# A change to a kernel

A Trainium2 kernel in Tile for eight cores. Each change is traced through the code before it is run; then its result is given, and at the end why.

## The inputs

From the reference program:

~~~python
D_MODEL = 2048
BATCH = 1
SEQ = 256
DEPTH = 1
CHUNK = 64
PLE_DIM = 256
EPS = 1e-6
GLA_HEADS = 4
GLA_DK = D_MODEL // (2 * GLA_HEADS)
GLA_DV = D_MODEL // GLA_HEADS
GLA_LOWRANK = 16
GLA_TAU = 16.0
DN_HEADS = 16
DN_DK = D_MODEL // DN_HEADS
DN_DV = D_MODEL // DN_HEADS
DN_CONV = 4
D_FF = 4 * D_MODEL
GLA_QK = GLA_HEADS * GLA_DK
GLA_V = GLA_HEADS * GLA_DV
DN_QK = DN_HEADS * DN_DK
DN_V = DN_HEADS * DN_DV
DN_QKV = 2 * DN_QK + DN_V
IN_SPLITS = (GLA_QK, GLA_QK, GLA_V, GLA_V, GLA_LOWRANK, DN_QKV, DN_V, DN_HEADS, DN_HEADS, D_MODEL, D_MODEL)
D_IN = 2 * GLA_QK + 2 * GLA_V + GLA_LOWRANK + DN_QKV + DN_V + 2 * DN_HEADS + 2 * D_MODEL
kernel_name = "hybrid_gla_gated_deltanet_block"
_first_inputs = setup_float32
~~~

The reference program's inputs, by name, type and shape, before any split over the cores:

~~~text
x: bfloat16 [1, 256, 2048]
p: bfloat16 [1, 1, 256, 256]
g_mix: bfloat16 [1, 2048]
w_in: bfloat16 [1, 2048, 18480]
gla_w2: bfloat16 [1, 16, 1024]
gla_b: bfloat16 [1, 1024]
gla_norm: bfloat16 [1, 512]
dn_conv: bfloat16 [1, 4, 6144]
dn_a_log: bfloat16 [1, 16]
dn_dt_bias: bfloat16 [1, 16]
dn_norm: bfloat16 [1, 128]
w_out: bfloat16 [1, 2048, 2048]
g_mlp: bfloat16 [1, 2048]
w_up: bfloat16 [1, 2048, 8192]
w_down: bfloat16 [1, 8192, 2048]
g_ple: bfloat16 [1, 2048]
w_ple_gate: bfloat16 [1, 2048, 2048]
w_ple_proj: bfloat16 [1, 256, 2048]
g_final: bfloat16 [2048]
~~~

## The kernel

This version passes the check below.

~~~python
import numpy as np
import concourse.bass as bass
from concourse import mybir
A = mybir.AluOpType
AF = mybir.ActivationFunctionType
F32 = mybir.dt.float32
F16 = mybir.dt.float16
BF = mybir.dt.bfloat16
AX = ("core_a", "core_b", "hbm")
PAIR = ("core_a", "core_b")
GROUPS = [list(range(8))]
EPS = 1e-6
LIM = 40.0
C_GQ, C_GK, C_GV, C_GG, C_LR = 0, 1024, 2048, 4096, 6144
C_DQ, C_DZ, C_DA, C_DB, C_GA, C_GB = 6160, 12304, 14352, 14368, 14384, 16432
def input_shard_spec():
    return {
        "w_out": (None, None, AX),
        "w_up": (None, None, AX),
        "w_down": (None, AX, None),
        "w_ple_gate": (None, None, AX),
        "w_ple_proj": (None, None, AX),
        "g_mlp": (None, AX),
        "g_ple": (None, AX),
        "g_final": (AX,),
        "dn_a_log": (None, AX),
        "dn_dt_bias": (None, AX),
        "gla_w2": (None, None, PAIR),
        "gla_b": (None, PAIR),
    }
def _const_table():
    j = np.arange(128)[:, None]
    i = np.arange(128)[None, :]
    one = np.ones((128, 128), np.float32)
    parts = [
        (i >= j).astype(np.float32), one,
        -(i > j).astype(np.float32), -one,
        (i // 16 == j // 16).astype(np.float32),
        ((i // 32 == j // 32) & (i // 16 != j // 16)).astype(np.float32),
        ((i // 64 == j // 64) & (i // 32 != j // 32)).astype(np.float32),
        (i // 64 != j // 64).astype(np.float32),
    ]
    return np.concatenate(parts, axis=1).astype(np.float16)
def kernel(tc, ins, outs):
    nc = tc.nc
    with tc.sbuf_pool(name="keep", bufs=1) as keep, tc.sbuf_pool(name="work", bufs=2) as work, \
            tc.sbuf_pool(name="wts", bufs=8) as wts, tc.sbuf_pool(name="bigs", bufs=3) as bigs, \
            tc.psum_pool(name="pacc", bufs=4) as pacc, tc.psum_pool(name="psm", bufs=4) as psm:
        _body(tc, nc, ins, outs, keep, work, wts, bigs, pacc, psm)
def _body(tc, nc, ins, outs, keep, work, wts, bigs, pacc, psm):
    V, S, G, T = nc.vector, nc.scalar, nc.gpsimd, nc.tensor
    def kt(shape, dt, name):
        return keep.tile(shape, dt, name=name)
    def wt(shape, dt, tag, bufs=None):
        return work.tile(shape, dt, name=tag, tag=tag, bufs=bufs)
    def wslot(shape):
        return wts.tile(shape, BF, name="w", tag="w")
    def big(shape, dt):
        return bigs.tile(shape, dt, name="big", tag="big")
    def m2(shape, dt):
        return keep.tile(shape, dt, name="m2", tag="m2", bufs=6)
    def pa(shape=(128, 2, 256), dt=F32):
        return pacc.tile(list(shape), dt, name="acc", tag="acc")
    def ps(shape, dt=F32):
        return psm.tile(list(shape), dt, name="sm", tag="sm")
    S.preload_act_table_set("natural_log_exp_and_others")
    gall = [kt([8, 128], F32, f"gall{b}") for b in range(2)]
    landa = [kt([128, 8, 256], BF, f"landa{b}") for b in range(2)]
    landb = [kt([128, 8, 256], BF, f"landb{b}") for b in range(2)]
    mall = [t[:].bitcast(F16) for t in landa]
    yr = fall = landa
    a2 = a3 = landb
    s2 = [kt([8, 128], F32, f"s2{b}") for b in range(2)]
    s3 = [kt([8, 128], F32, f"s3{b}") for b in range(2)]
    fsa = [kt([128, 8, 1], F32, f"fsa{b}") for b in range(2)]
    outs_all = [t[:] for l in (gall, landa, landb, s2, s3, fsa) for t in l]
    ctx = tc.collective(replica_groups=GROUPS, shared_outs=outs_all, sems=12)
    cc = ctx.__enter__()
    sem_i = iter(cc.sems)
    def send(*items, **kw):
        sem = next(sem_i)
        tot = 0
        for dst, src, pat, kind in items:
            tot += cc.remote_dma_broadcast_einops(dst[:], src, remote_sem=sem, **{kind: pat})
        return lambda: cc.wait_inc(sem, tot, acquire=[i[0][:] for i in items])
    x = ins["x"][0]
    xs = big([128, 2, 2048], BF)
    for b in range(2):
        nc.sync.dma_start(out=xs[:, b, :], in_=x[b * 128:(b + 1) * 128, :])
    grow = kt([16, 128], BF, "grow")
    S.dma_start(out=grow[:], in_=ins["g_mix"][0].rearrange("(k p) -> k p", p=128))
    pid = nc.sync.partition_id()
    gpid = nc.gpsimd.partition_id()
    vpid = nc.vector.partition_id()
    id32 = kt([128, 128], F32, "id32")
    G.memset(id32[:], 0.0)
    G.affine_select(out=id32[:], in_=id32[:], compare_op=A.not_equal, fill=1.0, base=0, pattern=[[-1, 128]], channel_multiplier=1)
    id16 = kt([128, 128], F16, "id16")
    V.tensor_copy(id16[:], id32[:])
    idb = kt([128, 128], BF, "idb")
    V.tensor_copy(idb[:], id32[:])
    w_in = ins["w_in"][0]
    wtile = {}
    def wrows(ap):
        return ap.rearrange("(k p) c -> p k c", p=128)
    def load_w(name, base, hd=False):
        t = wslot([128, 16, 256])
        off = (pid // 2) * 256 + base if hd else pid * 256 + base
        nc.sync.dma_start(out=t[:], in_=wrows(w_in[:, bass.ds(off, 256)]))
        wtile[name] = t
    load_w("dk", C_DQ + 2048)
    wsm = kt([128, 16, 48], BF, "wsm")
    nc.sync.dma_start(out=wsm[:, :, 0:16], in_=wrows(w_in[:, C_LR:C_LR + 16]))
    nc.sync.dma_start(out=wsm[:, :, 16:48], in_=wrows(w_in[:, C_DA:C_DA + 32]))
    load_w("gk", C_GK, True)
    ctab = nc.inline_tensor(_const_table())
    c16 = kt([128, 1024], F16, "c16")
    nc.sync.dma_start(out=c16[:], in_=ctab[:, :])
    load_w("gq", C_GQ, True)
    load_w("gv", C_GV)
    load_w("dv", C_DQ + 4096)
    load_w("dq", C_DQ)
    load_w("gb", C_GB)
    load_w("z", C_DZ)
    load_w("gg", C_GG)
    load_w("ga", C_GA)
    dtb = kt([128, 2], BF, "dtb")
    G.dma_start(out=dtb[:], in_=ins["dn_dt_bias"][0:1, :].to_broadcast([128, 2]))
    alog = kt([128, 2], BF, "alog")
    G.dma_start(out=alog[:], in_=ins["dn_a_log"][0:1, :].to_broadcast([128, 2]))
    crow = kt([12, 256], BF, "crow")
    for part in (1, 2, 0):
        G.dma_start(out=crow[part * 4:part * 4 + 4, :],
                    in_=ins["dn_conv"][0][:, bass.ds(gpid * 256 + part * 2048, 256)])
    w2 = kt([16, 256], BF, "w2")
    G.dma_start(out=w2[:], in_=ins["gla_w2"][0])
    vrow = kt([9, 128], BF, "vrow")
    G.dma_start(out=vrow[0:2, :], in_=ins["g_mlp"][0].rearrange("(k p) -> k p", p=128))
    G.dma_start(out=vrow[2:4, :], in_=ins["g_ple"][0].rearrange("(k p) -> k p", p=128))
    G.dma_start(out=vrow[4:6, :], in_=ins["gla_b"][0].rearrange("(k p) -> k p", p=128))
    G.dma_start(out=vrow[6:8, :],
                in_=ins["gla_norm"][0:1, bass.ds((gpid % 2) * 256, 256)].rearrange("a (k p) -> (a k) p", p=128))
    G.dma_start(out=vrow[8:9, :], in_=ins["dn_norm"][0:1, :])
    seltab = nc.inline_tensor(np.array([[1.0 if r // 2 == c // 2 else 0.0 for r in range(8)] for c in range(8)], np.float32), name="seltab")
    selc = kt([8, 1], F32, "selc")
    G.dma_start(out=selc[:], in_=seltab[bass.ds(gpid, 1), :].rearrange("a b -> b a"))
    nrm = kt([128, 640], BF, "nrm")
    G.dma_start(out=nrm[:, 0:512], in_=ins["gla_norm"][0:1, :].to_broadcast([128, 512]))
    G.dma_start(out=nrm[:, 512:640], in_=ins["dn_norm"][0:1, :].to_broadcast([128, 128]))
    xo = kt([128, 2, 256], BF, "xo")
    G.dma_start(out=xo[:], in_=x[:, bass.ds(gpid * 256, 256)].rearrange("(b p) c -> p b c", p=128))
    pp = kt([128, 2, 256], BF, "pp")
    G.dma_start(out=pp[:], in_=ins["p"][0, 0].rearrange("(b p) c -> p b c", p=128))
    wpj = kt([128, 2, 256], BF, "wpj")
    G.dma_start(out=wpj[:], in_=wrows(ins["w_ple_proj"][0]))
    gfb = kt([128, 256], BF, "gfb")
    G.dma_start(out=gfb[:], in_=ins["g_final"][:].rearrange("(a c) -> a c", a=1).to_broadcast([128, 256]))
    wo = wslot([128, 16, 256])
    nc.sync.dma_start(out=wo[:], in_=wrows(ins["w_out"][0]))
    wu = [wslot([128, 16, 256]) for _ in range(4)]
    for q in range(4):
        nc.sync.dma_start(out=wu[q][:], in_=wrows(ins["w_up"][0][:, q * 256:(q + 1) * 256]))
    wd = [wslot([128, 8, 512]) for _ in range(4)]
    for q in range(4):
        nc.sync.dma_start(out=wd[q][:], in_=wrows(ins["w_down"][0][:, q * 512:(q + 1) * 512]))
    wg = wslot([128, 16, 256])
    nc.sync.dma_start(out=wg[:], in_=wrows(ins["w_ple_gate"][0]))
    onesb = kt([128, 128], BF, "onesb")
    V.memset(onesb[:], 1.0)
    ones32 = kt([8, 128], F32, "ones32")
    V.memset(ones32[:], 1.0)
    epsc = kt([128, 4], F32, "epsc")
    V.memset(epsc[:, 0:1], EPS)
    V.memset(epsc[:, 1:2], 1.0)
    V.memset(epsc[:, 2:3], -0.5 * float(np.log(128.0)))
    V.memset(epsc[:, 3:4], 0.0)
    eps_ap = epsc[:, 0:1]
    one_ap = epsc[:, 1:2]
    pgm = ps([128, 16], BF)
    T.transpose(pgm[:], grow[:], idb[0:16, 0:16])
    gmix = kt([128, 16], F32, "gmix")
    V.tensor_copy(gmix[:], pgm[:])
    hT = big([128, 16, 256], F16)
    h16 = big([128, 2, 2048], F16)
    junk = [wt([128, 1024], BF, "ke") for i in range(2)]
    ss0 = kt([128, 2, 2], F32, "ss0")
    r0 = kt([128, 2], F32, "r0")
    for b in range(2):
        S.activation(junk[0][:], xs[:, b, 0:1024], AF.Square, accum_out=ss0[:, b, 0:1])
        V.scalar_tensor_tensor(junk[1][:], xs[:, b, 1024:2048], 1.0, xs[:, b, 1024:2048], A.mult, A.mult, accum_out=ss0[:, b, 1:2])
        V.tensor_tensor(r0[:, b:b + 1], ss0[:, b, 0:1], ss0[:, b, 1:2], A.add)
        S.activation(r0[:, b:b + 1], r0[:, b:b + 1], AF.Ln, bias=eps_ap, scale=1.0 / 2048)
        S.activation(r0[:, b:b + 1], r0[:, b:b + 1], AF.Exp, scale=-0.5)
        for hh in range(2):
            V.tensor_scalar(h16[:, b, hh * 1024:(hh + 1) * 1024], xs[:, b, hh * 1024:(hh + 1) * 1024], r0[:, b:b + 1], None, A.mult)
    for q in range(4):
        pt = ps([128, 4, 256], F16)
        for b in range(2):
            for k in range(4):
                c = (q * 4 + k) * 128
                T.transpose(pt[:, k, b * 128:(b + 1) * 128], h16[:, b, c:c + 128], id16[:])
        if q % 2 == 0:
            V.tensor_tensor(hT[:, q * 4:q * 4 + 4, :], pt[:], gmix[:, q * 4:q * 4 + 4].unsqueeze(2).to_broadcast([128, 4, 256]), A.mult)
        else:
            for k in range(4):
                S.activation(hT[:, q * 4 + k, :], pt[:, k, :], AF.Copy, scale=gmix[:, q * 4 + k:q * 4 + k + 1])
    U32 = kt([128, 256], F32, "U32")
    V.tensor_copy(U32[:], c16[:, 0:256])
    SNEG = c16[:, 256:512]
    INCL = c16[:, 0:256]
    BD16 = c16[:, 512:640]
    OFFM = [c16[:, 640 + 128 * l:768 + 128 * l] for l in range(3)]
    def projT(name):
        w = wtile[name]
        acc = pa()
        for t in range(2):
            for k in range(16):
                T.matmul(acc[:, t, :], w[:, k, t * 128:(t + 1) * 128], hT[:, k, :], start=(k == 0), stop=(k == 15))
        return acc
    def proj_rows(name):
        w = wtile[name]
        acc = pa()
        for b in range(2):
            for k in range(16):
                T.matmul(acc[:, b, :], hT[:, k, b * 128:(b + 1) * 128], w[:, k, :], start=(k == 0), stop=(k == 15))
        return acc
    psml = ps([128, 2, 48])
    for b in range(2):
        for k in range(16):
            T.matmul(psml[:, b, :], hT[:, k, b * 128:(b + 1) * 128], wsm[:, k, :], start=(k == 0), stop=(k == 15))
    sm = kt([128, 2, 20], F32, "smp")
    V.tensor_copy(sm[:, :, 0:16], psml[:, :, 0:16])
    V.tensor_copy(sm[:, :, 16:18], psml[:, :, bass.ds(vpid * 2 + 16, 2)])
    V.tensor_copy(sm[:, :, 18:20], psml[:, :, bass.ds(vpid * 2 + 32, 2)])
    av = kt([128, 2, 2], F32, "av")
    V.tensor_tensor(av[:], sm[:, :, 16:18], dtb[:].unsqueeze(1).to_broadcast([128, 2, 2]), A.add)
    sp = kt([128, 2, 2], F32, "sp")
    S.activation(sp[:], av[:], AF.Abs)
    S.activation(sp[:], sp[:], AF.Exp, scale=-1.0)
    S.activation(sp[:], sp[:], AF.Ln, bias=one_ap)
    V.scalar_tensor_tensor(sp[:], av[:], 0.0, sp[:], A.max, A.add)
    ea = kt([128, 2], F32, "ea")
    S.activation(ea[:], alog[:], AF.Exp)
    gt = kt([128, 2, 2], F32, "gt")
    V.scalar_tensor_tensor(gt[:], sp[:], -1.0, ea[:].unsqueeze(1).to_broadcast([128, 2, 2]), A.mult, A.mult)
    be = kt([128, 2, 2], F32, "be")
    V.tensor_scalar(be[:], sm[:, :, 18:20], -LIM, None, A.max)
    S.activation(be[:], be[:], AF.Exp, scale=-1.0)
    S.activation(be[:], be[:], AF.Ln, bias=one_ap)
    S.activation(be[:], be[:], AF.Exp, scale=-1.0)
    pgc = ps([128, 2, 2])
    T.matmul(pgc[:, 0, :], U32[:, 0:128], gt[:, 0, :], start=True, stop=True)
    T.matmul(pgc[:, 1, :], U32[:, 128:256], gt[:, 0, :], start=True, stop=False)
    T.matmul(pgc[:, 1, :], U32[:, 0:128], gt[:, 1, :], start=False, stop=True)
    gcol = kt([128, 2, 2], F32, "gcol")
    V.tensor_copy(gcol[:], pgc[:])
    E16 = []
    for hd in range(2):
        pgb = ps([128, 256])
        T.matmul(pgb[:, 0:128], gt[:, 0, hd:hd + 1].to_broadcast([128, 128]), U32[:, 0:128], start=True, stop=True)
        T.matmul(pgb[:, 128:256], gt[:, 0, hd:hd + 1].to_broadcast([128, 128]), U32[:, 128:256], start=True, stop=False)
        T.matmul(pgb[:, 128:256], gt[:, 1, hd:hd + 1].to_broadcast([128, 128]), U32[:, 0:128], start=False, stop=True)
        row = []
        for b in range(2):
            W = 256 - 128 * b
            d = wt([128, 256], F32, "dd")
            V.tensor_scalar(d[:, 0:W], pgb[:, 128 * b:256], gcol[:, b, hd:hd + 1], 0.0, A.subtract, A.min)
            e = kt([128, 2, W], F16, f"E{hd}{b}")
            S.activation(d[:, 0:W], d[:, 0:W], AF.Exp)
            G.tensor_tensor(e[:, 0, :], d[:, 0:W], INCL[:, 0:W], A.mult)
            G.tensor_tensor(e[:, 1, :], d[:, 0:W], SNEG[:, 0:W], A.mult)
            row.append(e)
        E16.append(row)
    bb = m2([128, 2, 256], F32)
    for hd in range(2):
        pbb = ps([128, 256])
        for b in range(2):
            T.matmul(pbb[:, b * 128:(b + 1) * 128], be[:, b, hd:hd + 1].to_broadcast([128, 128]), id32[:], start=True, stop=True)
        S.copy(bb[:, hd, :], pbb[:])
    def sigmoid_of(e, src):
        V.tensor_scalar(e, src, -LIM, None, A.max)
        S.activation(e, e, AF.Exp, scale=-1.0)
        S.activation(e, e, AF.Ln, bias=one_ap)
        S.activation(e, e, AF.Exp, scale=-1.0)
    def conv_part(name, part):
        acc = projT(name)
        zc = wt([128, 2, 260], F32, "zc", 1)
        V.memset(zc[:, :, 0:3], 0.0)
        S.copy(zc[:, :, 3:259], acc[:])
        c = wt([128, 2, 256], F32, "cv")
        for t in range(2):
            S.activation(c[:, t, :], acc[:, t, :], AF.Copy, scale=cw[:, t, part * 4 + 3:part * 4 + 4])
            for tap in range(3):
                V.scalar_tensor_tensor(c[:, t, :], zc[:, t, tap:tap + 256], cw[:, t, part * 4 + tap:part * 4 + tap + 1],
                                       c[:, t, :], A.mult, A.add)
        e = wt([128, 2, 256], F32, "ce")
        sigmoid_of(e[:], c[:])
        V.tensor_tensor(c[:], c[:], e[:], A.mult)
        return c
    def l2n(c, bias):
        sq = wt([128, 2, 256], BF, "csq")
        S.activation(sq[:], c[:], AF.Square)
        pn = ps([128, 2, 256])
        T.matmul(pn[:], onesb[:], sq[:], start=True, stop=True)
        r = wt([128, 2, 256], F32, "crs", 1)
        S.activation(r[:], pn[:], AF.Ln, bias=eps_ap)
        S.activation(r[:], r[:], AF.Exp, scale=-0.5, bias=bias)
        return r
    pcv = ps([128, 2, 12], BF)
    for t in range(2):
        T.transpose(pcv[:, t, :], crow[:, t * 128:(t + 1) * 128], idb[0:12, 0:12])
    cw = kt([128, 2, 12], F32, "cw")
    V.tensor_copy(cw[:], pcv[:])
    ck = conv_part("dk", 1)
    pv = ps([128, 9], BF)
    T.transpose(pv[:], vrow[:], idb[0:9, 0:9])
    vcol = kt([128, 9], F32, "vcol")
    V.tensor_copy(vcol[:], pv[:])
    gmlp, gple = vcol[:, 0:2], vcol[:, 2:4]
    glab, glan, dnn = vcol[:, 4:6], vcol[:, 6:8], vcol[:, 8:9]
    kh = kt([128, 2, 256], F16, "kh")
    kb = kt([128, 2, 256], F16, "kb")
    rk = l2n(ck, epsc[:, 3:4])
    V.tensor_tensor(kh[:], ck[:], rk[:], A.mult)
    V.tensor_tensor(kb[:], kh[:], bb[:], A.mult)
    NT = [kt([128, 2, 256 - 128 * b], F16, f"NT{b}") for b in range(2)]
    for b in range(2):
        W = 256 - 128 * b
        pk = ps([128, 2, W])
        for hd in range(2):
            T.matmul(pk[:, hd, :], kh[:, hd, b * 128:(b + 1) * 128], kb[:, hd, b * 128:256], start=True, stop=True)
            V.tensor_tensor(NT[b][:, hd, :], pk[:, hd, :], E16[hd][b][:, 1, :], A.mult)
    def pair_mm(l0, r0_, l1, r1_):
        p = ps([128, 2, 2, 128])
        for hd in range(2):
            T.matmul(p[:, hd, 0, :], l0(hd), r0_(hd), start=True, stop=True)
            T.matmul(p[:, hd, 1, :], l1(hd), r1_(hd), start=True, stop=True)
        return p
    I4 = id16[:].unsqueeze(1).unsqueeze(1).to_broadcast([128, 2, 2, 128])
    XT = []
    st = []
    for b in range(2):
        P = wt([128, 2, 2, 128], F16, f"P{b}")
        V.tensor_tensor(P[:, :, 1, :], NT[b][:, :, 0:128], BD16.unsqueeze(1).to_broadcast([128, 2, 128]), A.mult)
        pt = ps([128, 2, 128], F16)
        for hd in range(2):
            T.transpose(pt[:, hd, :], P[:, hd, 1, :], id16[:])
        S.copy(P[:, :, 0, :], pt[:])
        offs = []
        for l in range(3):
            o = kt([128, 2, 128], F16, f"off{b}{l}")
            G.tensor_tensor(o[:], NT[b][:, :, 0:128], OFFM[l].unsqueeze(1).to_broadcast([128, 2, 128]), A.mult)
            offs.append(o)
        X = wt([128, 2, 2, 128], F16, f"X{b}")
        V.tensor_tensor(X[:], P[:], I4, A.add)
        st.append([P, X, offs])
    for it in range(4):
        for b in range(2):
            P, X, offs = st[b]
            if it > 0:
                px = pair_mm(lambda h: X[:, h, 1, :], lambda h: P[:, h, 0, :], lambda h: P[:, h, 0, :], lambda h: X[:, h, 1, :])
                X2 = wt([128, 2, 2, 128], F16, f"X{b}")
                V.tensor_tensor(X2[:], px[:], X[:], A.add)
                st[b][1] = X2
            if it < 3:
                pp2 = pair_mm(lambda h: P[:, h, 1, :], lambda h: P[:, h, 0, :], lambda h: P[:, h, 0, :], lambda h: P[:, h, 1, :])
                P2 = wt([128, 2, 2, 128], F16, f"P{b}")
                S.copy(P2[:], pp2[:])
                st[b][0] = P2
    for l in range(3):
        for b in range(2):
            X, offs = st[b][1], st[b][2]
            py = ps([128, 2, 128])
            for hd in range(2):
                T.matmul(py[:, hd, :], offs[l][:, hd, :], X[:, hd, 0, :], start=True, stop=True)
            Y = wt([128, 2, 128], F16, f"Y{b}")
            S.copy(Y[:], py[:])
            px = pair_mm(lambda h: X[:, h, 1, :], lambda h: Y[:, h, :], lambda h: Y[:, h, :], lambda h: X[:, h, 1, :])
            X2 = wt([128, 2, 2, 128], F16, f"X{b}")
            V.tensor_tensor(X2[:], px[:], X[:], A.add)
            st[b][1] = X2
    lrT = kt([16, 256], F16, "lrT")
    plr = ps([16, 256])
    for b in range(2):
        T.transpose(plr[:, b * 128:(b + 1) * 128], sm[:, b, 0:16], id32[:])
    V.tensor_copy(lrT[:], plr[:])
    pf = ps([128, 2, 256])
    for t in range(2):
        T.matmul(pf[:, t, :], w2[:, t * 128:(t + 1) * 128], lrT[:], start=True, stop=True)
    lg = wt([128, 2, 256], F32, "lg", 1)
    mn = wt([128, 2, 256], F32, "mn", 1)
    cum = m2([128, 2, 256], F32)
    for t in range(2):
        S.activation(lg[:, t, :], pf[:, t, :], AF.Abs, bias=glab[:, t:t + 1])
        V.tensor_scalar(mn[:, t, :], pf[:, t, :], glab[:, t:t + 1], 0.0, A.add, A.min)
    S.activation(lg[:], lg[:], AF.Exp, scale=-1.0)
    S.activation(lg[:], lg[:], AF.Ln, bias=one_ap)
    for t in range(2):
        V.tensor_tensor_scan(cum[:, t, :], mn[:, t, :], lg[:, t, :], 0.0, A.add, A.subtract)
    refn = kt([128, 2, 4, 2], F32, "refn")
    V.memset(refn[:], 0.0)
    mid = cum[:].rearrange("p t (n c) -> p t n c", c=64)
    V.tensor_scalar(refn[:, :, :, 0], mid[:, :, :, 31], -1.0 / 16, None, A.mult)
    V.tensor_scalar(refn[:, :, :, 1], mid[:, :, :, 31], 1.0 / 16, None, A.mult)
    qe = wt([128, 2, 256], F32, "mn", 1)
    for t in range(2):
        for n in range(4):
            S.activation(qe[:, t, n * 64:(n + 1) * 64], cum[:, t, n * 64:(n + 1) * 64], AF.Exp, bias=refn[:, t, n, 0:1], scale=1.0 / 16)
    aq = projT("gq")
    qin = kt([128, 2, 256], BF, "qin")
    V.scalar_tensor_tensor(qin[:], aq[:], 1.0 / 16, qe[:], A.mult, A.mult)
    ak = projT("gk")
    gks = m2([128, 2, 256], F32)
    S.copy(gks[:], ak[:])
    kin = [kt([128, 2, 64 * (n + 1)], BF, f"kin{n}") for n in range(4)]
    for n in range(4):
        W = 64 * (n + 1)
        ke = wt([128, 2, 256], F32, "ke")
        for t in range(2):
            S.activation(ke[:, t, 0:W], cum[:, t, 0:W], AF.Exp, bias=refn[:, t, n, 1:2], scale=-1.0 / 16)
        V.tensor_tensor(kin[n][:], ke[:, :, 0:W], gks[:, :, 0:W], A.mult)
    av_ = proj_rows("gv")
    gv = kt([128, 2, 256], F16, "gv")
    S.copy(gv[:], av_[:])
    AT = kt([128, 2, 256], F16, "AT")
    psc = ps([128, 2, 256])
    V.memset(AT[:], 0.0)
    for n in range(4):
        for b in range(n // 2 + 1):
            r = min(128, 64 * (n + 1) - 128 * b)
            for t in range(2):
                T.matmul(psc[0:r, b, n * 64:(n + 1) * 64], kin[n][:, t, b * 128:b * 128 + r], qin[:, t, n * 64:(n + 1) * 64],
                         start=(t == 0), stop=(t == 1))
            if b < n // 2:
                V.tensor_copy(AT[:, b, n * 64:(n + 1) * 64], psc[:, b, n * 64:(n + 1) * 64])
            else:
                m = U32[0:r, (n % 2) * 64:(n % 2) * 64 + 64]
                V.tensor_tensor(AT[0:r, b, n * 64:(n + 1) * 64], psc[0:r, b, n * 64:(n + 1) * 64], m, A.mult)
    og = m2([128, 2, 256], F32)
    gwait = []
    for h in range(2):
        hs = slice(h * 128, h * 128 + 128)
        pog = ps([128, 2, 128])
        for t in range(2):
            for b in range(h + 1):
                T.matmul(pog[:, t, :], gv[:, b, t * 128:(t + 1) * 128], AT[:, b, hs], start=(b == 0), stop=(b == h))
        gsq = wt([128, 2, 128], BF, "csqh")
        S.activation(gsq[:], pog[:], AF.Square)
        V.tensor_copy(og[:, :, hs], pog[:])
        pgs = ps([1, 128])
        for t in range(2):
            T.matmul(pgs[:], onesb[:, 0:1], gsq[:, t, :], start=(t == 0), stop=(t == 1))
        gss = kt([1, 128], F32, f"gss{h}")
        V.tensor_copy(gss[:], pgs[:])
        w_ = send((gall[h], gss[:], "R p f -> S (R p) f", "repeat"))
        w_()
    sel8 = kt([8, 128], F32, "sel8")
    V.tensor_scalar(sel8[:], ones32[:], selc[:, 0:1], None, A.mult)
    cv = conv_part("dv", 2)
    vb = kt([128, 2, 256], F16, "vb")
    V.tensor_tensor(vb[:], cv[:], bb[:], A.mult)
    vr = kt([128, 2, 2, 128], F16, "vr")
    pvr = ps([128, 2, 2, 128], F16)
    for hd in range(2):
        for b in range(2):
            T.transpose(pvr[:, hd, b, :], vb[:, hd, b * 128:(b + 1) * 128], id16[:])
    S.copy(vr[:], pvr[:])
    cq = conv_part("dq", 0)
    qh = kt([128, 2, 256], F16, "qh")
    rq = l2n(cq, epsc[:, 2:3])
    V.tensor_tensor(qh[:], cq[:], rq[:], A.mult)
    PT = [kt([128, 2, 256 - 128 * b], F16, f"PT{b}") for b in range(2)]
    for b in range(2):
        W = 256 - 128 * b
        pq = ps([128, 2, W])
        for hd in range(2):
            T.matmul(pq[:, hd, :], kh[:, hd, b * 128:(b + 1) * 128], qh[:, hd, b * 128:256], start=True, stop=True)
            V.tensor_tensor(PT[b][:, hd, :], pq[:, hd, :], E16[hd][b][:, 0, :], A.mult)
    vn = [kt([128, 2, 128], F16, f"vn{b}") for b in range(2)]
    p1 = ps([128, 2, 128])
    for hd in range(2):
        T.matmul(p1[:, hd, :], st[0][1][:, hd, 1, :], vr[:, hd, 0, :], start=True, stop=True)
    V.tensor_copy(vn[0][:], p1[:])
    p2 = ps([128, 2, 128])
    for hd in range(2):
        T.matmul(p2[:, hd, :], NT[0][:, hd, 128:256], vn[0][:, hd, :], start=True, stop=True)
    rhs2 = kt([128, 2, 128], F16, "rhs2")
    V.tensor_tensor(rhs2[:], p2[:], vr[:, :, 1, :], A.add)
    p3 = ps([128, 2, 128])
    for hd in range(2):
        T.matmul(p3[:, hd, :], st[1][1][:, hd, 1, :], rhs2[:, hd, :], start=True, stop=True)
    V.tensor_copy(vn[1][:], p3[:])
    od = m2([128, 2, 256], F32)
    for h in range(2):
        hs = slice(h * 128, h * 128 + 128)
        pod = ps([128, 2, 128])
        for hd in range(2):
            T.matmul(pod[:, hd, :], vn[0][:, hd, :], PT[0][:, hd, hs], start=True, stop=(h == 0))
            if h:
                T.matmul(pod[:, hd, :], vn[1][:, hd, :], PT[1][:, hd, :], start=False, stop=True)
        osq = wt([128, 2, 128], BF, "csqh")
        S.activation(osq[:], pod[:], AF.Square)
        pn = ps([128, 2, 128])
        T.matmul(pn[:], onesb[:], osq[:], start=True, stop=True)
        rd = wt([128, 2, 128], F32, "h1", 3)
        S.activation(rd[:], pn[:], AF.Ln, bias=eps_ap, scale=1.0 / 128)
        S.activation(rd[:], rd[:], AF.Exp, scale=-0.5)
        V.tensor_tensor(od[:, :, hs], pod[:], rd[:], A.mult)
    for h in range(2):
        hs = slice(h * 128, h * 128 + 128)
        pgn = ps([128, 128])
        T.matmul(pgn[:], sel8[:], gall[h][:], start=True, stop=True)
        rg = wt([128, 128], F32, "rg")
        S.activation(rg[:], pgn[:], AF.Ln, bias=eps_ap, scale=1.0 / 512)
        S.activation(rg[:], rg[:], AF.Exp, scale=-0.5)
        V.tensor_tensor(og[:, :, hs], og[:, :, hs], rg[:].unsqueeze(1).to_broadcast([128, 2, 128]), A.mult)
    gmx = kt([128, 2], F32, "gmx")
    V.tensor_reduce(gmx[:, 0:1], nrm[:], axis=mybir.AxisListType.X, op=A.max, apply_absolute_value=True)
    V.tensor_scalar(gmx[:, 0:1], gmx[:, 0:1], 1e-30, None, A.max)
    V.reciprocal(gmx[:, 1:2], gmx[:, 0:1])
    nn = kt([128, 3], F32, "nn")
    V.tensor_scalar(nn[:, 0:2], glan, gmx[:, 1:2], None, A.mult)
    V.tensor_scalar(nn[:, 2:3], dnn, gmx[:, 1:2], None, A.mult)
    def proj_h(name, hs):
        w = wtile[name]
        acc = pa((128, 2, 128))
        for t in range(2):
            for k in range(16):
                T.matmul(acc[:, t, :], w[:, k, t * 128:(t + 1) * 128], hT[:, k, hs], start=(k == 0), stop=(k == 15))
        return acc
    def softplus_neg(p):
        e = wt([128, 2, 128], F32, "eh", 3)
        V.tensor_scalar(e[:], p[:], -LIM, None, A.max)
        S.activation(e[:], e[:], AF.Exp, scale=-1.0)
        S.activation(e[:], e[:], AF.Ln, bias=one_ap)
        return e
    mx = [kt([128, 2, 128], F16, f"mx{h}") for h in range(2)]
    for h in range(2):
        hs = slice(h * 128, h * 128 + 128)
        terms = []
        for sname, gname, o, ncol in (("z", "gb", od, lambda t: nn[:, 2:3]), ("gg", "ga", og, lambda t: nn[:, t:t + 1])):
            p2_ = proj_h(sname, hs)
            e2 = softplus_neg(p2_)
            mm = wt([128, 2, 128], F32, "h1", 3)
            for t in range(2):
                V.scalar_tensor_tensor(mm[:, t, :], p2_[:, t, :], ncol(t), o[:, t, hs], A.mult, A.mult)
            p1_ = proj_h(gname, hs)
            e1 = softplus_neg(p1_)
            V.tensor_tensor(e1[:], e1[:], e2[:], A.add)
            S.activation(e1[:], e1[:], AF.Exp, scale=-1.0)
            V.tensor_tensor(mm[:], mm[:], e1[:], A.mult)
            terms.append(mm)
        V.tensor_tensor(mx[h][:], terms[0][:], terms[1][:], A.add)
        send((mall[h], mx[h][:].rearrange("p t s -> p (t s)"), "R p f -> S p R f", "repeat"))()
    pxo = ps([128, 2, 256], BF)
    for t in range(2):
        for b in range(2):
            T.transpose(pxo[:, t, b * 128:(b + 1) * 128], xo[:, b, t * 128:(t + 1) * 128], idb[:])
    xoT = kt([128, 2, 256], BF, "xoT")
    V.tensor_copy(xoT[:], pxo[:])
    ppT = kt([128, 2, 256], BF, "ppT")
    ppp = ps([128, 2, 256], BF)
    for t in range(2):
        for b in range(2):
            T.transpose(ppp[:, t, b * 128:(b + 1) * 128], pp[:, b, t * 128:(t + 1) * 128], idb[:])
    V.tensor_copy(ppT[:], ppp[:])
    ppj = ps([128, 2, 256])
    for b in range(2):
        for k in range(2):
            T.matmul(ppj[:, b, :], ppT[:, k, b * 128:(b + 1) * 128], wpj[:, k, :], start=(k == 0), stop=(k == 1))
    prj_ = m2([128, 2, 256], F32)
    V.tensor_copy(prj_[:], ppj[:])
    x2 = m2([128, 2, 256], F32)
    x3 = m2([128, 2, 256], F32)
    r2 = [kt([128, 128], F32, f"r2{h}") for h in range(2)]
    def gather_rows(xt, gcol_, hs, dst, dsum, label):
        pay = kt([128, 2, 128], BF, "pay" + label)
        for t in range(2):
            S.activation(pay[:, t, :], xt[:, t, hs], AF.Copy, scale=gcol_[:, t:t + 1])
        sq = wt([128, 2, 128], BF, "csqh")
        V.tensor_tensor(sq[:], xt[:, :, hs], xt[:, :, hs], A.mult)
        pss = ps([1, 128])
        for t in range(2):
            T.matmul(pss[:], onesb[:, 0:1], sq[:, t, :], start=(t == 0), stop=(t == 1))
        ssr = kt([1, 128], F32, "ssr" + label)
        V.tensor_copy(ssr[:], pss[:])
        send((dst, pay[:].rearrange("p t s -> p (t s)"), "R p f -> S p R f", "repeat"),
             (dsum, ssr[:], "R p f -> S (R p) f", "repeat"))()
    for h in range(2):
        hs = slice(h * 128, h * 128 + 128)
        pw = pa((128, 2, 128))
        for t in range(2):
            for k in range(16):
                T.matmul(pw[:, t, :], wo[:, k, t * 128:(t + 1) * 128], mall[h][:, k // 2, (k % 2) * 128:(k % 2) * 128 + 128], start=(k == 0), stop=(k == 15))
        V.scalar_tensor_tensor(x2[:, :, hs], pw[:], gmx[:, 0:1], xoT[:, :, hs], A.mult, A.add)
        gather_rows(x2, gmlp, hs, a2[h], s2[h], f"2{h}")
    u = [wt([128, 8, 128], BF, "cv") for h in range(2)]
    yp_ = big([128, 2, 8, 256], BF)
    yp = [yp_[:, h, :, :] for h in range(2)]
    for h in range(2):
        pr2 = ps([128, 128])
        T.matmul(pr2[:], ones32[:], s2[h][:], start=True, stop=True)
        S.activation(r2[h][:], pr2[:], AF.Ln, bias=eps_ap, scale=1.0 / 2048)
        S.activation(r2[h][:], r2[h][:], AF.Exp, scale=-0.5)
        for m in range(4):
            pu = pa((128, 2, 128))
            for t in range(2):
                for k in range(16):
                    T.matmul(pu[:, t, :], wu[m][:, k, t * 128:(t + 1) * 128], a2[h][:, k // 2, (k % 2) * 128:(k % 2) * 128 + 128], start=(k == 0), stop=(k == 15))
            tr = wt([128, 2, 128], F32, "h1", 3)
            V.scalar_tensor_tensor(tr[:], pu[:], 0.0, r2[h][:].unsqueeze(1).to_broadcast([128, 2, 128]), A.max, A.mult)
            S.activation(u[h][:, m * 2:m * 2 + 2, :], tr[:], AF.Square)
    prj, x3r = prj_, m2([128, 2, 256], F32)
    x4 = m2([128, 2, 256], F32)
    def down(h):
        for m in range(4):
            py = pa((128, 4, 128))
            for j in range(4):
                for k in range(8):
                    T.matmul(py[:, j, :], wd[m][:, k, j * 128:(j + 1) * 128], u[h][:, k, :], start=(k == 0), stop=(k == 7))
            for j in range(2):
                dst = yp_[:, h, m * 2 + j, :].rearrange("p (t s) -> p t s", t=2)
                if j == 0:
                    V.tensor_copy(dst, py[:, 0:2, :])
                else:
                    S.copy(dst, py[:, 2:4, :])
        send((yr[h], yp_[:, h, :, :], "R p S f -> S p R f", "rearrange"))()
    def reduce_y(h):
        hs = slice(h * 128, h * 128 + 128)
        psum = ps([128, 2, 128])
        for r in range(8):
            T.matmul(psum[:].rearrange("p t s -> p (t s)"), idb[:], yr[h][:, r, :], start=(r == 0), stop=(r == 7))
        V.tensor_tensor(x3[:, :, hs], psum[:], x2[:, :, hs], A.add)
        gather_rows(x3, gple, hs, a3[h], s3[h], f"3{h}")
        px3 = ps([128, 256])
        for t in range(2):
            T.transpose(px3[:, t * 128:(t + 1) * 128], x3[:, t, hs], id32[:])
        V.tensor_copy(x3r[:, h, :], px3[:])
    def side(b):
        pr3 = ps([128, 1])
        T.matmul(pr3[:], s3[b][:], ones32[:, 0:1], start=True, stop=True)
        r3 = kt([128, 1], F32, f"r3{b}")
        S.activation(r3[:], pr3[:], AF.Ln, bias=eps_ap, scale=1.0 / 2048)
        S.activation(r3[:], r3[:], AF.Exp, scale=-0.5)
        pgt = pa((128, 256))
        for k in range(16):
            T.matmul(pgt[:], a3[b][:, k // 2, (k % 2) * 128:(k % 2) * 128 + 128], wg[:, k, :], start=(k == 0), stop=(k == 15))
        e = wt([128, 256], F32, "h1", 3)
        V.tensor_scalar(e[:], pgt[:], r3[:], -LIM, A.mult, A.max)
        S.activation(e[:], e[:], AF.Exp, scale=-1.0)
        S.activation(e[:], e[:], AF.Ln, bias=one_ap)
        S.activation(e[:], e[:], AF.Exp, scale=-1.0)
        V.tensor_tensor(e[:], e[:], prj[:, b, :], A.mult)
        V.tensor_tensor(x4[:, b, :], e[:], x3r[:, b, :], A.add)
        fin = kt([128, 256], BF, f"fin{b}")
        fss = kt([128, 1], F32, f"fss{b}")
        V.tensor_tensor(fin[:], x4[:, b, :], gfb[:], A.mult)
        fj = wt([128, 256], F32, "h1", 3)
        S.activation(fj[:], x4[:, b, :], AF.Square, accum_out=fss[:])
        send((fall[b], fin[:], "R p f -> S p R f", "repeat"), (fsa[b], fss[:], "R p f -> S p R f", "repeat"))()
    def final(b):
        r4 = kt([128, 1], F32, f"r4{b}")
        V.tensor_reduce(r4[:], fsa[b][:].rearrange("p r o -> p (r o)"), axis=mybir.AxisListType.X, op=A.add)
        S.activation(r4[:], r4[:], AF.Ln, bias=eps_ap, scale=1.0 / 2048)
        S.activation(r4[:], r4[:], AF.Exp, scale=-0.5)
        ot = ot_[:, b, :]
        for q in range(2):
            src = fall[b][:, q * 4:q * 4 + 4, :].rearrange("p r c -> p (r c)")
            dst = ot[:, q * 1024:(q + 1) * 1024]
            if q == 0:
                V.tensor_scalar(dst, src, r4[:], None, A.mult)
            else:
                S.activation(dst, src, AF.Copy, scale=r4[:])
            nc.sync.dma_start(out=outs[0][0, b * 128:(b + 1) * 128, q * 1024:(q + 1) * 1024], in_=dst)
    ot_ = big([128, 2, 2048], BF)
    down(0)
    down(1)
    reduce_y(0)
    side(0)
    reduce_y(1)
    final(0)
    side(1)
    final(1)
    ctx.__exit__(None, None, None)
class _null:
    def __enter__(self):
        return self
    def __exit__(self, *a):
        return False
~~~

## The check

Each version is built for the chip and then run in the instruction-level simulator with its race detector on. The run must end, and the outputs must be finite and agree with the reference within bounds. A version can fail by a data race, a semaphore race, a deadlock, NaN or inf, wrong values, a read of memory that it has not written, or a refusal by the build. The simulator fills memory that was never written with NaN and refuses most reads of bytes that still belong to an earlier tile. Tile gives a tile its slot at its first write; tiles of one tag take their slots in the order in which the code first writes them, while other ready work may be reordered; a deadlock over slots is found when the kernel is built.

## Change 1, to the kernel above

~~~diff
--- before.py
+++ after.py
@@ -90,7 +90,6 @@
     grow = kt([16, 128], BF, "grow")
     S.dma_start(out=grow[:], in_=ins["g_mix"][0].rearrange("(k p) -> k p", p=128))
     pid = nc.sync.partition_id()
-    gpid = nc.gpsimd.partition_id()
     vpid = nc.vector.partition_id()
     id32 = kt([128, 128], F32, "id32")
     G.memset(id32[:], 0.0)
@@ -108,53 +107,50 @@
         off = (pid // 2) * 256 + base if hd else pid * 256 + base
         nc.sync.dma_start(out=t[:], in_=wrows(w_in[:, bass.ds(off, 256)]))
         wtile[name] = t
+    def small(shape, name, src, dt=BF, dst=None):
+        t = kt(shape, dt, name)
+        nc.sync.dma_start(out=t[:], in_=src)
+        return t
     load_w("dk", C_DQ + 2048)
     wsm = kt([128, 16, 48], BF, "wsm")
     nc.sync.dma_start(out=wsm[:, :, 0:16], in_=wrows(w_in[:, C_LR:C_LR + 16]))
     nc.sync.dma_start(out=wsm[:, :, 16:48], in_=wrows(w_in[:, C_DA:C_DA + 32]))
+    dtb = small([128, 2], "dtb", ins["dn_dt_bias"][0:1, :].to_broadcast([128, 2]))
+    alog = small([128, 2], "alog", ins["dn_a_log"][0:1, :].to_broadcast([128, 2]))
     load_w("gk", C_GK, True)
+    crow = [kt([4, 256], BF, f"crow{part}") for part in range(3)]
+    def load_conv(part):
+        nc.sync.dma_start(out=crow[part][:], in_=ins["dn_conv"][0][:, bass.ds(pid * 256 + part * 2048, 256)])
+    load_conv(1)
     ctab = nc.inline_tensor(_const_table())
-    c16 = kt([128, 1024], F16, "c16")
-    nc.sync.dma_start(out=c16[:], in_=ctab[:, :])
+    c16 = small([128, 1024], "c16", ctab[:, :], F16)
     load_w("gq", C_GQ, True)
+    glabr = small([2, 128], "glabr", ins["gla_b"][0].rearrange("(k p) -> k p", p=128))
+    w2 = small([16, 256], "w2", ins["gla_w2"][0])
     load_w("gv", C_GV)
+    seltab = nc.inline_tensor(np.array([[1.0 if r // 2 == c // 2 else 0.0 for r in range(8)] for c in range(8)], np.float32), name="seltab")
+    selc = small([8, 1], "selc", seltab[bass.ds(pid, 1), :].rearrange("a b -> b a"), F32)
+    load_conv(2)
     load_w("dv", C_DQ + 4096)
+    load_conv(0)
     load_w("dq", C_DQ)
+    vrow = kt([7, 128], BF, "vrow")
+    nc.sync.dma_start(out=vrow[4:6, :],
+                      in_=ins["gla_norm"][0:1, bass.ds((pid % 2) * 256, 256)].rearrange("a (k p) -> (a k) p", p=128))
+    nc.sync.dma_start(out=vrow[6:7, :], in_=ins["dn_norm"][0:1, :])
+    nc.sync.dma_start(out=vrow[0:2, :], in_=ins["g_mlp"][0].rearrange("(k p) -> k p", p=128))
+    nc.sync.dma_start(out=vrow[2:4, :], in_=ins["g_ple"][0].rearrange("(k p) -> k p", p=128))
+    load_w("z", C_DZ)
+    nrm = kt([128, 640], BF, "nrm")
+    nc.sync.dma_start(out=nrm[:, 0:512], in_=ins["gla_norm"][0:1, :].to_broadcast([128, 512]))
+    nc.sync.dma_start(out=nrm[:, 512:640], in_=ins["dn_norm"][0:1, :].to_broadcast([128, 128]))
     load_w("gb", C_GB)
-    load_w("z", C_DZ)
+    xo = small([128, 2, 256], "xo", x[:, bass.ds(pid * 256, 256)].rearrange("(b p) c -> p b c", p=128))
     load_w("gg", C_GG)
+    pp = small([128, 2, 256], "pp", ins["p"][0, 0].rearrange("(b p) c -> p b c", p=128))
+    wpj = small([128, 2, 256], "wpj", wrows(ins["w_ple_proj"][0]))
     load_w("ga", C_GA)
-    dtb = kt([128, 2], BF, "dtb")
-    G.dma_start(out=dtb[:], in_=ins["dn_dt_bias"][0:1, :].to_broadcast([128, 2]))
-    alog = kt([128, 2], BF, "alog")
-    G.dma_start(out=alog[:], in_=ins["dn_a_log"][0:1, :].to_broadcast([128, 2]))
-    crow = kt([12, 256], BF, "crow")
-    for part in (1, 2, 0):
-        G.dma_start(out=crow[part * 4:part * 4 + 4, :],
-                    in_=ins["dn_conv"][0][:, bass.ds(gpid * 256 + part * 2048, 256)])
-    w2 = kt([16, 256], BF, "w2")
-    G.dma_start(out=w2[:], in_=ins["gla_w2"][0])
-    vrow = kt([9, 128], BF, "vrow")
-    G.dma_start(out=vrow[0:2, :], in_=ins["g_mlp"][0].rearrange("(k p) -> k p", p=128))
-    G.dma_start(out=vrow[2:4, :], in_=ins["g_ple"][0].rearrange("(k p) -> k p", p=128))
-    G.dma_start(out=vrow[4:6, :], in_=ins["gla_b"][0].rearrange("(k p) -> k p", p=128))
-    G.dma_start(out=vrow[6:8, :],
-                in_=ins["gla_norm"][0:1, bass.ds((gpid % 2) * 256, 256)].rearrange("a (k p) -> (a k) p", p=128))
-    G.dma_start(out=vrow[8:9, :], in_=ins["dn_norm"][0:1, :])
-    seltab = nc.inline_tensor(np.array([[1.0 if r // 2 == c // 2 else 0.0 for r in range(8)] for c in range(8)], np.float32), name="seltab")
-    selc = kt([8, 1], F32, "selc")
-    G.dma_start(out=selc[:], in_=seltab[bass.ds(gpid, 1), :].rearrange("a b -> b a"))
-    nrm = kt([128, 640], BF, "nrm")
-    G.dma_start(out=nrm[:, 0:512], in_=ins["gla_norm"][0:1, :].to_broadcast([128, 512]))
-    G.dma_start(out=nrm[:, 512:640], in_=ins["dn_norm"][0:1, :].to_broadcast([128, 128]))
-    xo = kt([128, 2, 256], BF, "xo")
-    G.dma_start(out=xo[:], in_=x[:, bass.ds(gpid * 256, 256)].rearrange("(b p) c -> p b c", p=128))
-    pp = kt([128, 2, 256], BF, "pp")
-    G.dma_start(out=pp[:], in_=ins["p"][0, 0].rearrange("(b p) c -> p b c", p=128))
-    wpj = kt([128, 2, 256], BF, "wpj")
-    G.dma_start(out=wpj[:], in_=wrows(ins["w_ple_proj"][0]))
-    gfb = kt([128, 256], BF, "gfb")
-    G.dma_start(out=gfb[:], in_=ins["g_final"][:].rearrange("(a c) -> a c", a=1).to_broadcast([128, 256]))
+    gfb = small([128, 256], "gfb", ins["g_final"][:].rearrange("(a c) -> a c", a=1).to_broadcast([128, 256]))
     wo = wslot([128, 16, 256])
     nc.sync.dma_start(out=wo[:], in_=wrows(ins["w_out"][0]))
     wu = [wslot([128, 16, 256]) for _ in range(4)]
@@ -181,29 +177,27 @@
     gmix = kt([128, 16], F32, "gmix")
     V.tensor_copy(gmix[:], pgm[:])
     hT = big([128, 16, 256], F16)
-    h16 = big([128, 2, 2048], F16)
     junk = [wt([128, 1024], BF, "ke") for i in range(2)]
     ss0 = kt([128, 2, 2], F32, "ss0")
     r0 = kt([128, 2], F32, "r0")
-    for b in range(2):
-        S.activation(junk[0][:], xs[:, b, 0:1024], AF.Square, accum_out=ss0[:, b, 0:1])
-        V.scalar_tensor_tensor(junk[1][:], xs[:, b, 1024:2048], 1.0, xs[:, b, 1024:2048], A.mult, A.mult, accum_out=ss0[:, b, 1:2])
-        V.tensor_tensor(r0[:, b:b + 1], ss0[:, b, 0:1], ss0[:, b, 1:2], A.add)
-        S.activation(r0[:, b:b + 1], r0[:, b:b + 1], AF.Ln, bias=eps_ap, scale=1.0 / 2048)
-        S.activation(r0[:, b:b + 1], r0[:, b:b + 1], AF.Exp, scale=-0.5)
-        for hh in range(2):
-            V.tensor_scalar(h16[:, b, hh * 1024:(hh + 1) * 1024], xs[:, b, hh * 1024:(hh + 1) * 1024], r0[:, b:b + 1], None, A.mult)
-    for q in range(4):
-        pt = ps([128, 4, 256], F16)
-        for b in range(2):
+    dg = kt([128, 2, 128], F16, "dg")
+    for b in range(2):
+        S.activation(junk[0][:], xs[:, b, 0:1024], AF.Square, scale=2048.0 ** -0.5, accum_out=ss0[:, b, 0:1])
+        V.scalar_tensor_tensor(junk[1][:], xs[:, b, 1024:2048], 1.0 / 2048, xs[:, b, 1024:2048], A.mult, A.mult, accum_out=ss0[:, b, 1:2])
+        V.tensor_scalar(r0[:, b:b + 1], ss0[:, b, 0:1], ss0[:, b, 1:2], EPS, A.add, A.add)
+        G.tensor_scalar(r0[:, b:b + 1], r0[:, b:b + 1], -0.5, None, A.pow)
+        V.tensor_scalar(dg[:, b, :], id16[:], r0[:, b:b + 1], None, A.mult)
+        for q in range(4):
+            pt = (ps if q < 2 else pa)((128, 4, 128))
             for k in range(4):
                 c = (q * 4 + k) * 128
-                T.transpose(pt[:, k, b * 128:(b + 1) * 128], h16[:, b, c:c + 128], id16[:])
-        if q % 2 == 0:
-            V.tensor_tensor(hT[:, q * 4:q * 4 + 4, :], pt[:], gmix[:, q * 4:q * 4 + 4].unsqueeze(2).to_broadcast([128, 4, 256]), A.mult)
-        else:
-            for k in range(4):
-                S.activation(hT[:, q * 4 + k, :], pt[:, k, :], AF.Copy, scale=gmix[:, q * 4 + k:q * 4 + k + 1])
+                T.matmul(pt[:, k, :], xs[:, b, c:c + 128], dg[:, b, :], start=True, stop=True)
+            hs = slice(b * 128, b * 128 + 128)
+            if q % 2 == 0:
+                V.tensor_tensor(hT[:, q * 4:q * 4 + 4, hs], pt[:], gmix[:, q * 4:q * 4 + 4].unsqueeze(2).to_broadcast([128, 4, 128]), A.mult)
+            else:
+                for k in range(4):
+                    S.activation(hT[:, q * 4 + k, hs], pt[:, k, :], AF.Copy, scale=gmix[:, q * 4 + k:q * 4 + k + 1])
     U32 = kt([128, 256], F32, "U32")
     V.tensor_copy(U32[:], c16[:, 0:256])
     SNEG = c16[:, 256:512]
@@ -306,18 +300,14 @@
         S.activation(r[:], pn[:], AF.Ln, bias=eps_ap)
         S.activation(r[:], r[:], AF.Exp, scale=-0.5, bias=bias)
         return r
-    pcv = ps([128, 2, 12], BF)
-    for t in range(2):
-        T.transpose(pcv[:, t, :], crow[:, t * 128:(t + 1) * 128], idb[0:12, 0:12])
     cw = kt([128, 2, 12], F32, "cw")
-    V.tensor_copy(cw[:], pcv[:])
+    def conv_cols(part):
+        pcv = ps([128, 2, 4], BF)
+        for t in range(2):
+            T.transpose(pcv[:, t, :], crow[part][:, t * 128:(t + 1) * 128], idb[0:4, 0:4])
+        V.tensor_copy(cw[:, :, part * 4:part * 4 + 4], pcv[:])
+    conv_cols(1)
     ck = conv_part("dk", 1)
-    pv = ps([128, 9], BF)
-    T.transpose(pv[:], vrow[:], idb[0:9, 0:9])
-    vcol = kt([128, 9], F32, "vcol")
-    V.tensor_copy(vcol[:], pv[:])
-    gmlp, gple = vcol[:, 0:2], vcol[:, 2:4]
-    glab, glan, dnn = vcol[:, 4:6], vcol[:, 6:8], vcol[:, 8:9]
     kh = kt([128, 2, 256], F16, "kh")
     kb = kt([128, 2, 256], F16, "kb")
     rk = l2n(ck, epsc[:, 3:4])
@@ -379,6 +369,10 @@
             X2 = wt([128, 2, 2, 128], F16, f"X{b}")
             V.tensor_tensor(X2[:], px[:], X[:], A.add)
             st[b][1] = X2
+    pgb_ = ps([128, 2], BF)
+    T.transpose(pgb_[:], glabr[:], idb[0:2, 0:2])
+    glab = kt([128, 2], F32, "glab")
+    V.tensor_copy(glab[:], pgb_[:])
     lrT = kt([16, 256], F16, "lrT")
     plr = ps([16, 256])
     for b in range(2):
@@ -456,6 +450,7 @@
         w_()
     sel8 = kt([8, 128], F32, "sel8")
     V.tensor_scalar(sel8[:], ones32[:], selc[:, 0:1], None, A.mult)
+    conv_cols(2)
     cv = conv_part("dv", 2)
     vb = kt([128, 2, 256], F16, "vb")
     V.tensor_tensor(vb[:], cv[:], bb[:], A.mult)
@@ -465,6 +460,7 @@
         for b in range(2):
             T.transpose(pvr[:, hd, b, :], vb[:, hd, b * 128:(b + 1) * 128], id16[:])
     S.copy(vr[:], pvr[:])
+    conv_cols(0)
     cq = conv_part("dq", 0)
     qh = kt([128, 2, 256], F16, "qh")
     rq = l2n(cq, epsc[:, 2:3])
@@ -514,6 +510,11 @@
         S.activation(rg[:], pgn[:], AF.Ln, bias=eps_ap, scale=1.0 / 512)
         S.activation(rg[:], rg[:], AF.Exp, scale=-0.5)
         V.tensor_tensor(og[:, :, hs], og[:, :, hs], rg[:].unsqueeze(1).to_broadcast([128, 2, 128]), A.mult)
+    pv = ps([128, 7], BF)
+    T.transpose(pv[:], vrow[:], idb[0:7, 0:7])
+    vcol = kt([128, 7], F32, "vcol")
+    V.tensor_copy(vcol[:], pv[:])
+    gmlp, gple, glan, dnn = vcol[:, 0:2], vcol[:, 2:4], vcol[:, 4:6], vcol[:, 6:7]
     gmx = kt([128, 2], F32, "gmx")
     V.tensor_reduce(gmx[:, 0:1], nrm[:], axis=mybir.AxisListType.X, op=A.max, apply_absolute_value=True)
     V.tensor_scalar(gmx[:, 0:1], gmx[:, 0:1], 1e-30, None, A.max)
@@ -640,8 +641,8 @@
         pr3 = ps([128, 1])
         T.matmul(pr3[:], s3[b][:], ones32[:, 0:1], start=True, stop=True)
         r3 = kt([128, 1], F32, f"r3{b}")
-        S.activation(r3[:], pr3[:], AF.Ln, bias=eps_ap, scale=1.0 / 2048)
-        S.activation(r3[:], r3[:], AF.Exp, scale=-0.5)
+        V.tensor_scalar(r3[:], pr3[:], 1.0 / 2048, EPS, A.mult, A.add)
+        G.tensor_scalar(r3[:], r3[:], -0.5, None, A.pow)
         pgt = pa((128, 256))
         for k in range(16):
             T.matmul(pgt[:], a3[b][:, k // 2, (k % 2) * 128:(k % 2) * 128 + 128], wg[:, k, :], start=(k == 0), stop=(k == 15))
@@ -661,8 +662,8 @@
     def final(b):
         r4 = kt([128, 1], F32, f"r4{b}")
         V.tensor_reduce(r4[:], fsa[b][:].rearrange("p r o -> p (r o)"), axis=mybir.AxisListType.X, op=A.add)
-        S.activation(r4[:], r4[:], AF.Ln, bias=eps_ap, scale=1.0 / 2048)
-        S.activation(r4[:], r4[:], AF.Exp, scale=-0.5)
+        V.tensor_scalar(r4[:], r4[:], 1.0 / 2048, EPS, A.mult, A.add)
+        G.tensor_scalar(r4[:], r4[:], -0.5, None, A.pow)
         ot = ot_[:, b, :]
         for q in range(2):
             src = fall[b][:, q * 4:q * 4 + 4, :].rearrange("p r c -> p (r c)")
~~~

### Trace

1. Inventory, in diff order.
- `gpid` is removed.
- `small` is added. It makes a `keep` tile and loads it on the sync queue.
- All gpsimd loads move to sync, interleaved with `load_w`. `z` now precedes `gb`.
- `crow` goes from one [12,256] tile to three [4,256] tiles. `vrow` goes from 9 rows to 7. `glabr` [2,128] is new.
- `h16` goes. `dg` [128,2,128] F16 arrives. The `hT` transposes become matmuls into `ps` and `pa` tiles.
- `r0` comes from scaled sums and a gpsimd `A.pow`.
- `conv_cols` replaces the single `pcv` block. `glab` becomes its own tile. `pv`/`vcol` move down.
- `r3` and `r4` use V then G in place of Ln/Exp.

2. Does any use of `gpid` survive? `dn_conv`, `seltab`, `gla_norm` and `xo` now all use `pid`, which is the sync engine's value on sync DMAs. The `vpid` uses remain on vector. Names close.

3. Are the moved loads legal on sync? The Trainium skill's DMA page allows casts only from GpSimd. `g_mix` already lands in BF through `S.dma_start`, and `x` and the weights land in BF through sync, so those inputs are bf16. The printed list of inputs gives bfloat16 for `dn_a_log`, `gla_b` and the other small inputs too. No cast is visible. `selc` is F32 from an F32 table.

4. Sync order against the eight `w` slots. First writes: dk, gk, gq, gv, dv, dq, z, gb fill slots 0 to 7. `gg` needs dk's slot, `ga` gq's, `wo` gk's, `wu[0]` gv's, `wu[3]` z's, `wd[0]` gb's, `wd[3]` wo's, `wg` wu[0]'s. Does dk's release need a load behind `gg`? `conv_part("dk", 1)` needs `hT`, `crow[1]` and `idb`; `load_conv(1)` precedes gq. `projT("gk")` follows `cum`, which needs `w2` and `glabr`, both before gv. dv and dq need `load_conv(2)` and `load_conv(0)`, each placed ahead of its weights. z's last read at h=1 needs `nn`, hence `vrow` and `nrm`, both ahead of `gg`, and `ga`, which waits only for gq. No cycle.

5. Norm arithmetic. Square with scale 2048^-0.5 sums x²/2048 over the first half; the vector form gives x·(1/2048)·x over the second. Adding both and EPS gives mean plus eps; power -0.5 gives the former result. `tensor_scalar` takes one [P,1] F32 scalar and one immediate, as the `gcol` line already does. `r0`, `r3` and `r4` are SBUF tiles when G touches them; `pr3` in PSUM is read by V only. The Trainium skill does not say whether pow is available on GpSimd. The bases are positive, so no NaN arises.

6. New transposing matmul. `out[m,n] = sum_k xs[k,c+m]*dg[k,n]`, which is `xs[n,c+m]*r0[n]`. BF against F16 matches `w` against `hT`. `pt` is 4·128·4 = 2048 bytes, one bank. First trip b=0,q=0 uses psm, q=2 uses pacc; last b=1,q=3 uses the fourth acc tile. Each k has start and stop, so no accumulation is open when a later start clears the bank's bits. `hs` halves cover `hT` wholly.

7. Small transposes. `pcv` [128,2,4] BF: t=1 starts at byte 8, with even runs. `pgb_` has two elements. `pv` has seven; the skill's PSUM page says an odd count zeroes the half-word after the end, and only columns 0 to 6 are read. Columns: `gmlp` 0:2, `gple` 2:4, `glan` 4:6, `dnn` 6:7, matching the rows loaded. `glab` is written before `S.activation(lg...)`, `vcol` before `nn`. `cw` columns `part*4..+4` are written before each `conv_part`.

8. `big` has three slots: xs, hT, `yp_`, and then `ot_` in xs's slot, which is free after the matmuls. It closes.

9. Space. Removing `h16` saves nothing, since `bigs` stays three slots of 8192. Growth in `keep`: `crow` +1024, `dg` +512, `glabr` +256, `glab` +32 = 1824 bytes. The pools are nearly full, so they are added in bytes, with 32-byte padding.
- wts 8·8192 = 65536; bigs 24576; m2 6·2048 = 12288. Sum 102400.
- work: ke 4096, dd 2048, zc 2080, cv 4096, ce 4096, csq 2048, crs 2048, P/X 8192, Y 2048, lg 2048, mn 2048, csqh 1024, h1 3072, eh 3072, rg 1024. Sum 43040, running 145440.

10. `keep`, grouped by size.
- 4096: landa and landb, 4 → 16384.
- c16 2048, wsm 1536, nrm 1280 → 21248.
- 1024, 19 tiles: E00, E10, U32, kh, kb, NT0, qin, kin3, gv, AT, vb, vr, qh, PT0, xoT, ppT, xo, pp, wpj → 19456, running 40704.
- kin2 768 → 41472.
- 512, 46 tiles: gall 2, s2 2, s3 2, id32, crow 3, w2, gfb, ones32, dg, E01, E11, NT1, off 6, lrT, kin1, gss 2, sel8, PT1, vn 2, rhs2, mx 2, r2 2, pay 4, ssr 4, fin 2 → 23552, running 65024.
- 256, 7 tiles: id16, idb, grow, glabr, vrow, onesb, kin0 → 66816.
- smp 160, cw 96, gmix 64, refn 64 → 67200.
- 32, 24 tiles (fsa 2, dtb, alog, selc, epsc, ss0, r0, av, sp, gt, be, gcol, ea, glab, vcol, gmx, nn, r3 2, r4 2, fss 2) → 67968.

Total 145440 + 67968 = 213408.

11. Against the limit: the skill's SBUF page gives 224 KiB less 16 KiB of descriptor scratch, 208 KiB = 212992. The new total is 416 bytes over. The earlier version, 213408 − 1824 = 211584, fits with 1408 to spare, which agrees with its passing. Tiles on few partitions still reserve their bytes on all partitions, so `crow` in three tiles does cost 1536. The page writes "≈208", so the margin is thin but points over.

12. Weighing. Data flow, slot order and arithmetic hold. The one fault found is that `keep`, `work`, `wts` and `bigs` together outgrow the partition, met at build before anything runs. GpSimd pow remains a secondary build doubt. The forecast is a refusal for lack of space, with uncertainty from the 416-byte margin.

Verdict before the run: the build refuses it (chance of passing: 36 in 100).

### Result

The version was refused by the build.

~~~text
AssertionError: tensor_scalar on nc.gpsimd: op0=pow and op1=bypass must each be one of bypass, add, subtract, mult, max, min, is_equal, is_gt, is_ge, is_le, is_lt, the Pool engine's TENSOR_SCALAR op set (neuron-cc: NCC_IXCG966 "Instruction engine check failed (Pool)"; a bit-vector op pair is a Vector-engine-only form there, NCC_IBIR766). not_equal and the bit-vector ops run on nc.vector.tensor_scalar; divide, pow, mod and abs_max on neither engine's tensor_scalar
~~~

## Trying a fix

The message refuses `op0=pow` with `op1=bypass` in a `tensor_scalar` on `nc.gpsimd`: pow is outside the Pool engine's op set. The change wrote three such lines, `G.tensor_scalar(..., -0.5, None, A.pow)`, on `r0`, `r3` and `r4`. The first in code order, on `r0`, is enough to stop the build; the other two carry the same slip. Step 5 only doubted this and step 12 ranked it secondary. The message also names pow among the ops that neither engine's `tensor_scalar` takes, so moving the lines to `V` cures nothing. Each base already holds mean plus `EPS`. A repair must supply its power -0.5: `exp(-0.5 * ln(base))` on ScalarE, as the earlier kernel did, from the preloaded set that holds both functions. `EPS` must not be added again through `bias`.

~~~diff
--- before.py
+++ after.py
@@ -186,5 +186,6 @@
         V.scalar_tensor_tensor(junk[1][:], xs[:, b, 1024:2048], 1.0 / 2048, xs[:, b, 1024:2048], A.mult, A.mult, accum_out=ss0[:, b, 1:2])
         V.tensor_scalar(r0[:, b:b + 1], ss0[:, b, 0:1], ss0[:, b, 1:2], EPS, A.add, A.add)
-        G.tensor_scalar(r0[:, b:b + 1], r0[:, b:b + 1], -0.5, None, A.pow)
+        S.activation(r0[:, b:b + 1], r0[:, b:b + 1], AF.Ln)
+        S.activation(r0[:, b:b + 1], r0[:, b:b + 1], AF.Exp, scale=-0.5)
         V.tensor_scalar(dg[:, b, :], id16[:], r0[:, b:b + 1], None, A.mult)
         for q in range(4):
@@ -643,5 +644,6 @@
         r3 = kt([128, 1], F32, f"r3{b}")
         V.tensor_scalar(r3[:], pr3[:], 1.0 / 2048, EPS, A.mult, A.add)
-        G.tensor_scalar(r3[:], r3[:], -0.5, None, A.pow)
+        S.activation(r3[:], r3[:], AF.Ln)
+        S.activation(r3[:], r3[:], AF.Exp, scale=-0.5)
         pgt = pa((128, 256))
         for k in range(16):
@@ -664,5 +666,6 @@
         V.tensor_reduce(r4[:], fsa[b][:].rearrange("p r o -> p (r o)"), axis=mybir.AxisListType.X, op=A.add)
         V.tensor_scalar(r4[:], r4[:], 1.0 / 2048, EPS, A.mult, A.add)
-        G.tensor_scalar(r4[:], r4[:], -0.5, None, A.pow)
+        S.activation(r4[:], r4[:], AF.Ln)
+        S.activation(r4[:], r4[:], AF.Exp, scale=-0.5)
         ot = ot_[:, b, :]
         for q in range(2):
~~~

No pow is left in the kernel, and all three bases are positive SBUF values, so Ln and Exp give finite results with the intended `EPS`. The patch adds no tile. The risk is a fault the first one hid: a recount again gives 213408 bytes for the four SBUF pools against 212992, 416 over. If that limit is exact, the build next refuses for space, which is somewhat more likely than a pass. Chance of passing: 35 in 100.

The patched version was refused by the build.

~~~text
ValueError: Not enough space for pool "bigs" with 24 kb per partition, max_allocated=0 in MemoryType.SB. There was 23.4375 kb per partition left
Pool allocated at kernel.py:47
~~~

### A second try, on top of the first

The pow fault is gone; the space fault of steps 9 to 11, which it hid, now shows. Pool `bigs` asks for 24 kb, its three slots of 8192, and 23.4375 kb is left, so 0.5625 kb, 576 bytes, are lacking. The direction of step 11 holds; its 416 was 160 bytes short. The change set it off with 1824 bytes of new `keep` tiles: `crow` 1024, `dg` 512, `glabr` 256, `glab` 32. A repair must free 576 bytes. `dg` is last read by the `hT` matmuls, before either `gsq`, so a 512-byte slot of tag `csqh` can hold it. `lrT` is last read by the `pf` matmuls, before `rg` is written, so a 512-byte slot of tag `rg` can hold it. Both tags exist in `work` with two slots. This frees 1024 bytes and leaves the split loads alone.

~~~diff
--- before.py
+++ after.py
@@ -181,5 +181,5 @@
     ss0 = kt([128, 2, 2], F32, "ss0")
     r0 = kt([128, 2], F32, "r0")
-    dg = kt([128, 2, 128], F16, "dg")
+    dg = wt([128, 2, 128], F16, "csqh")
     for b in range(2):
         S.activation(junk[0][:], xs[:, b, 0:1024], AF.Square, scale=2048.0 ** -0.5, accum_out=ss0[:, b, 0:1])
@@ -375,5 +375,5 @@
     glab = kt([128, 2], F32, "glab")
     V.tensor_copy(glab[:], pgb_[:])
-    lrT = kt([16, 256], F16, "lrT")
+    lrT = wt([16, 256], F16, "rg")
     plr = ps([16, 256])
     for b in range(2):
~~~

Neither tag grows, since both tiles take exactly 512 bytes per partition, so 1024 bytes freed against 576 leave 448. Only the third tile of each tag waits for the moved one: `gsq` at h=1 for `dg`, `rg` at h=1 for `lrT`. Their readers depend on nothing written later, so no cycle over slots arises. What remains is a scheduling or race fault that the two refusals hid; the slot and data-flow steps of the trace found none. Chance of passing: 86 in 100.

The patched version passed the check.

The run confirms the repair of both refusals in the simulator; the patched version was not run on a chip. The patch cures the faults. Each move alone frees 512 bytes, less than the 576 lacking, so both are needed beside the other tiles as they stand. It gives up the Pool form of the power for `r0`, `r3` and `r4`, and two tiles of their own. No other printed line holds `A.pow`.

## Why change 1 failed

Two rules decide this case. The first is that the Pool engine's `tensor_scalar` takes only a fixed set of ops, and `pow` is outside it. That rule comes from the message of the build. Before the change these lines computed the power with `S.activation`, Ln and then Exp, so no Pool op set applied to them.

The second is that all SBUF pools that are open at the same time, here all four, have to fit in one partition together, and a `keep` tile under a name of its own holds its bytes for the whole kernel, on however few partitions it is used. The Trainium skill's SBUF page puts the usable size at about 208 KiB. The earlier kernel fitted because its `keep` tiles took 1792 bytes less: the growth of 1824, less 32 for `vcol`, which fell from nine F32 values (64 bytes with padding) to seven (32). By the second message that left 1216 bytes free.

On a chip. The build refuses this version, so no program exists and nothing reaches a chip.

The trace in hindsight. The outcome was right, and by the build's first refusal the cause was wrong. Step 5 touched the real line and left it as a doubt about whether pow is available on GpSimd; its operand check covered the scalars, not the op, and step 12 called the doubt secondary.

The space fault of steps 11 and 12 was real, but it came second. Step 11's "416 bytes over" should be 576. Step 9's growth of 1824 leaves out the 32 bytes that `vcol` gave back, so the net growth is 1792; by the message, step 11's "1408 to spare" should be 1216. The runs do not show whether the 160 bytes between 416 and 576 lie in the sum or in the limit.

Step 8's "`big` has three slots" holds. The patched version leaves the moved loads on sync, so its passing agrees with step 3, which found no cast.

To carry over. When a change puts a computation into a `tensor_scalar`, check the op itself against the op set of that instruction on that engine, not only the operands' memory and shapes: `pow` is refused on `nc.gpsimd` and on `nc.vector` alike. When a sum of the pools comes out over the limit, treat it as a fault of its own that the first refusal may hide, and size the repair by the amount that the build's message gives, since a count by hand can differ from it.
